# A change to a kernel

A Trainium2 kernel in Tile. Each change is traced through the code before it is run; then its result is given, and at the end why.

## The inputs

From the reference program:

~~~python
D_MODEL = 1024
BATCH = 1
SEQ = 512
DEPTH = 2
CHUNK = 64
HGRN_BLOCK = 16
SB_BLOCK = 128
N_EVEN = (DEPTH + 1) // 2
N_ODD = DEPTH // 2
A_HEADS = 4
A_DK = 128
A_DV = 128
A_QK = A_HEADS * A_DK
A_V = A_HEADS * A_DV
B_HEADS = 4
B_HD = 128
B_WIDTH = B_HEADS * B_HD
P_EVEN = 2 * A_QK + 2 * A_V + 3 * B_WIDTH
MIX_EVEN = A_V + B_WIDTH
C_HEADS = 8
C_DQK = 64
C_DV = 128
C_QK = C_HEADS * C_DQK
C_V = C_HEADS * C_DV
C_CONV = 4
P_ODD = 2 * C_QK + 2 * C_V + 2 * C_HEADS
FFN_DIM = 2816
FFN_CONV = 3
EPS = 1e-6
kernel_name = 'hybrid_hgrn2_stickbreak_mlstm_convglu'
_drawn_inputs = setup_inputs
def setup_inputs(seed: int = 0) -> dict:
    key = jax.random.key(seed)
    ks = jax.random.split(key, 24)
    def nrm(k, shape, scale):
        return jax.random.normal(k, shape, jnp.float32) * scale
    d = D_MODEL
    gate_b = jnp.concatenate([
        nrm(ks[13], (N_ODD, C_HEADS), 0.1),
        jnp.linspace(3.0, 6.0, C_HEADS, dtype=jnp.float32)[None, :] + nrm(ks[14], (N_ODD, C_HEADS), 0.1)], axis=-1)
    return {
        'x': nrm(ks[0], (BATCH, SEQ, d), 1.0),
        'c': nrm(ks[1], (BATCH, d), 1.0),
        'ada_w': nrm(ks[2], (DEPTH, d, 6 * d), 0.5 * d ** -0.5),
        'ada_b': nrm(ks[3], (DEPTH, 6 * d), 0.02),
        'norm_mix_g': 1.0 + nrm(ks[4], (DEPTH, d), 0.02),
        'norm_ffn_g': 1.0 + nrm(ks[5], (DEPTH, d), 0.02),
        'even_w_in': nrm(ks[6], (N_EVEN, d, P_EVEN), d ** -0.5),
        'even_w_out': nrm(ks[7], (N_EVEN, MIX_EVEN, d), MIX_EVEN ** -0.5),
        'hgrn_lb': nrm(ks[8], (N_EVEN, A_QK), 0.5),
        'hgrn_norm_g': 1.0 + nrm(ks[9], (N_EVEN, A_V), 0.02),
        'odd_w_in': nrm(ks[10], (N_ODD, d, P_ODD), d ** -0.5),
        'odd_conv_w': nrm(ks[11], (N_ODD, C_CONV, 2 * C_QK), C_CONV ** -0.5),
        'odd_conv_b': nrm(ks[12], (N_ODD, 2 * C_QK), 0.02),
        'odd_gate_b': gate_b,
        'odd_norm_g': 1.0 + nrm(ks[15], (N_ODD, C_V), 0.02),
        'odd_w_out': nrm(ks[16], (N_ODD, C_V, d), C_V ** -0.5),
        'ffn_w_in': nrm(ks[17], (DEPTH, d, 2 * FFN_DIM), d ** -0.5),
        'ffn_conv_w': nrm(ks[18], (DEPTH, FFN_CONV, FFN_DIM), FFN_CONV ** -0.5),
        'ffn_conv_b': nrm(ks[19], (DEPTH, FFN_DIM), 0.02),
        'ffn_w_out': nrm(ks[20], (DEPTH, FFN_DIM, d), FFN_DIM ** -0.5),
        'final_g': 1.0 + nrm(ks[21], (d,), 0.02),
    }
def setup_inputs(seed=0):
    import zlib
    import numpy as np
    out = dict(_drawn_inputs(seed))
    spreads = {}
    factors = {'norm_mix_g': 6.407,
     'norm_ffn_g': 6.259,
     'hgrn_norm_g': 8.0,
     'odd_conv_b': 64.0,
     'odd_norm_g': 200.0,
     'ffn_conv_b': 8.0,
     'final_g': 20.989}
    for name, (base, spread) in spreads.items():
        noise = np.random.default_rng([zlib.crc32(name.encode()), seed]).standard_normal(out[name].shape)
        drawn = base * np.exp(spread * noise) if base else spread * noise
        out[name] = jnp.asarray(drawn.astype(out[name].dtype))
    for name, factor in factors.items():
        out[name] = (out[name] * factor).astype(out[name].dtype)
    return out
~~~

## The kernel

This version passes the check below. Parts that the changes do not touch are left out, as marked.

~~~python
from contextlib import ExitStack, nullcontext
import concourse.bass as bass
import concourse.tile as tile
from concourse import mybir
from concourse.masks import make_identity
from concourse._compat import with_exitstack
F32 = mybir.dt.float32
F32R = mybir.dt.float32r
U8 = mybir.dt.uint8
AF = mybir.ActivationFunctionType
ALU = mybir.AluOpType
P = 128
D = 1024
T = 512
KD = D // P
NCH = T // P
F = 2816
NF = F // P
# ... lines 19 to 32 left out
class Weight:
    def __init__(self, name, index):
        self.name, self.index = name, index
    def __getitem__(self, key):
        rows, cols = key
        return self.name, self.index, rows.start or 0, rows.stop or D, cols.start, cols.stop
class Packer:
    def __init__(self):
        self.sets, self.size = {}, 0
    def place(self, srcs):
        key = tuple(srcs)
        if key not in self.sets:
            n = sum((r1 - r0) // P * (c1 - c0) for _, _, r0, r1, c0, c1 in key)
# ... lines 46 to 48 left out
    def fill(self, flat, arrays):
        for key, (o, n) in self.sets.items():
            to = flat[o:o + P * n].reshape(P, -1, sum(c1 - c0 for *_, c0, c1 in key))
            at = 0
            for name, i, r0, r1, c0, c1 in key:
                to[:, :, at:at + c1 - c0] = arrays[name][i, r0:r1, c0:c1].reshape(-1, P, c1 - c0).transpose(1, 0, 2)
                at += c1 - c0
@with_exitstack
def trunk(ctx: ExitStack, tc: tile.TileContext, packer, xT, par_d, masks_d, adaT, wflat, outT):
# ... lines 58 to 68 stand in the diff
    mxp = ctx.enter_context(tc.tile_pool(name="mxp", bufs=4, space=bass.MemoryType.PSUM))
    uid = [0]
    def nm(s):
        uid[0] += 1
        return f"{s}_{uid[0]}"
    def wt(name, shape=None, dt=F32):
        t = work.tile([P, 520], dt, tag="w", name=nm(name))
        if shape is None:
            return t[:, 0:T]
        n = 1
        for d in shape[1:]:
            n *= d
        t = t[:shape[0], 0:n]
        return t if len(shape) == 2 else t.rearrange("p (a b) -> p a b", a=shape[1])
    def ps_acc():
        return acc.tile([P, T], F32, tag="acc", name=nm("acc"))
    def ps_mx():
        return mxp.tile([P, T], F32, tag="mx", name=nm("mx"))
    def drain(gen, hooks=None):
        for i, _ in enumerate(gen):
            if hooks and i in hooks:
                hooks[i]()
    pin = tc.keep_in_program_order
# ... lines 92 to 98 left out
    def pc(name, i=0, n=1):
        o = PAR[name] + i
        return par[:, o:o + n]
# ... lines 102 to 113 left out
    cs = const.tile([P, KD], F32, name="cs")
    nc.scalar.activation(cs, pc("c", 0, 8), AF.Sigmoid)
    nc.vector.tensor_mul(cs, cs, pc("c", 0, 8))
    csb = const.tile([P, D], F32, name="csb")
    for i in range(2):
        ps = ps_mx()
        for j in range(4):
            nc.tensor.transpose(ps[:, j * P:(j + 1) * P], cs[:, i * 4 + j:i * 4 + j + 1].to_broadcast([P, P]), ident)
        pin(nc.vector.tensor_copy(csb[:, i * T:(i + 1) * T], ps))
    gains = const.tile([P, 12], F32, name="gains")
    nc.gpsimd.tensor_scalar(gains[:, 0:4], pc("hgrn_g", 0, 4), float(P) ** 0.5, None, op0=ALU.mult)
    nc.gpsimd.tensor_scalar(gains[:, 4:12], pc("onorm_g", 0, 8), float(P) ** 0.5, None, op0=ALU.mult)
    mod = const.tile([P, 96], F32, name="mod")
    affA = const.tile([P, 4, KD], F32, name="affA")
    def ada_load(layer, c, tile_):
        r0 = (layer * 48 + c) * P
        nc.sync.dma_start(tile_, adaT[r0:r0 + P, :])
    def ada_column(layer, c, tile_):
        o = layer * 48 + c
        return nc.vector.tensor_tensor_reduce(out=tile_, in0=tile_, in1=csb, scale=1.0, scalar=pc("ada_b", o),
                                       op0=ALU.mult, op1=ALU.add, accum_out=mod[:, o:o + 1])
# ... lines 135 to 141 stand in the diff
    def spread(gen, side, first, every):
        for i, n in enumerate(gen):
            if i >= first and (i - first) % every == 0:
                next(side, None)
            yield n
    def modc(layer, part, j):
        o = layer * 48 + part * 8 + j
        return mod[:, o:o + 1]
    def make_affine(layer, which, j0=0, n=KD):
        g = pc("mix_g" if which == 0 else "ffn_g", layer * 8 + j0, n)
        o = layer * 48 + (1 if which == 0 else 4) * 8 + j0
        i = layer * 2 + which
        return nc.vector.scalar_tensor_tensor(affA[:, i, j0:j0 + n], mod[:, o:o + n], 1.0, g, op0=ALU.add, op1=ALU.mult)
    def load(raw, srcs):
# ... lines 156 to 175 stand in the diff
        nc.tensor.matmul(out, ah, bh, start=start, stop=False)
# ... lines 177 to 183 stand in the diff
                ts = slice(hf * 256, hf * 256 + 256)
# ... lines 185 to 192 stand in the diff
            return
        for s in range(tiles):
# ... lines 195 to 215 stand in the diff
        def __init__(self, t0, n):
            self.t0, self.n, self.count = t0, n, 0
# ... lines 218 to 224 stand in the diff
                self.sum = s
            elif self.count < KD:
                if self.count == 2:
                    first, self.sum = self.sum, small.tile([P, 256], F32, tag="sqa", name=nm("sqa"), bufs=2)[:, :self.n]
                    nc.vector.tensor_add(self.sum, first, s)
                else:
                    nc.vector.tensor_add(self.sum, self.sum, s)
            else:
                self.last = s
        def ssq(self):
            self.ps = ssq_of((self.sum, self.last), self.n // P)
        def rstd(self):
            return rstd_of(self.ps, self.n // P)
    def ssq_of(parts, nt):
        ps = ps_mx()
        for i, s in enumerate(parts):
            with behind():
                for t in range(nt):
                    nc.tensor.matmul(ps[:, t:t + 1], s[:, t * P:(t + 1) * P], ones1, start=(i == 0 and t == 0),
                                     stop=(i == len(parts) - 1), skip_group_check=True)
        return ps
    def rstd_of(ps, nt):
        v = small.tile([P, NCH], F32, tag="nv", name=nm("nv"))[:, :nt]
        nc.scalar.activation(v, ps[:, 0:nt], AF.Identity, bias=eps_t, scale=1.0 / D)
        r = small.tile([P, NCH], F32, tag="nr", name=nm("nr"))[:, :nt]
        nc.gpsimd.tensor_tensor(r, v, mhalf[:, :nt], op=ALU.pow)
        rb = ps_mx()
        with behind():
            for t in range(nt):
                nc.tensor.transpose(rb[:, t * P:(t + 1) * P], r[:, t:t + 1].to_broadcast([P, P]), ident)
        return rb[:, :nt * P]
    class Handoff:
# ... lines 257 to 263 stand in the diff
                make_affine(self.layer, self.which)
# ... lines 265 to 271 stand in the diff
        i = layer * 2 + which
        for j in js:
            if h[j] is None:
# ... lines 275 to 285 stand in the diff
    def halves_out(w, row0, kn, acts, layer, which, hand, i0, i1, ksplit=None):
        cols = 512 if kn <= 4 else 256
        nb = cols // P
        n = D // cols
        held = {}
        hooks = hand.hooks(0, i0, i1)
        for hf in range(2):
            st = hand.st[hf] = Stat(hf * 256, 256)
# ... lines 294 to 301 stand in the diff
                    ranges = [range(ksplit), range(ksplit, kn)]
                for ks_ in ranges:
                    for s in range(nb):
                        if pss[s] is None:
                            pss[s] = ps_acc()[:, :256]
# ... lines 307 to 313 stand in the diff
                            continue
                        j = cb * nb + s
                        x_update(ps, layer, which, j, st.sl)
                        st.add(j)
                        if hf == 1 and done in hooks:
                            hooks[done]()
# ... lines 320 to 331 stand in the diff
        ssq = small.tile([P, NCH], F32, tag="hs", name=nm("hs"))
        for t in range(NCH):
            junk = small.tile([P, P], F32, tag="junk", name=nm("junk"), bufs=2)
            if scales is None:
                nc.scalar.activation(junk, ops_list[t], AF.Square, accum_out=ssq[:, t:t + 1])
            else:
                nc.scalar.activation(junk, ops_list[t], AF.Square, scale=scales[:, t:t + 1], accum_out=ssq[:, t:t + 1])
        r = small.tile([P, NCH], F32, tag="hr", name=nm("hr"))
        nc.gpsimd.tensor_scalar(r, ssq, P * EPS, None, op0=ALU.add)
        nc.gpsimd.tensor_tensor(r, r, mhalf, op=ALU.pow)
        return r
    def weave(chains, cover, width=2):
# ... lines 344 to 346 left out
        while active or pending:
            while len(active) < width and pending and pending[0][0]():
                active.append(pending.pop(0)[1]())
# ... lines 350 to 427 left out
        on = wt("on", [P, NCH, P])
# ... lines 429 to 440 left out
    def sb_head(hd, q, k, vb, out):
# ... lines 442 to 468 left out
        ops = ps_mx()
        hs = slice(hd * P, (hd + 1) * P)
        with behind():
            for kb in range(NCH):
                nc.tensor.matmul(ops[:, kb * P:], vb[kb][:, hs], AT[kb][:, kb * P:], start=(kb == 0), stop=(kb == NCH - 1),
                                 skip_group_check=True)
        hi = wt("obh", dt=F32R)
        lo = wt("obl", dt=F32R)
        nc.scalar.copy(hi, ops)
        nc.vector.tensor_sub(lo, ops, hi.bitcast(F32))
        out[4 + hd] = (hi, lo)
        yield 1
    def even_layer():
        w = even_w_in[0]
        h = [None] * KD
        va, vb = [None] * NCH, [None] * NCH
        qs, ks, ff, kk, qa, Qa = ([None] * 4 for _ in range(6))
        o = [None] * 8
        last_keep = [None]
        def keep(dst, i0, name):
            def sink(s, ps):
                dst[i0 + s] = wt(name)
                nc.scalar.copy(dst[i0 + s], ps)
                last_keep[0] = nc.cur_bb.bb.instructions[-1]
# ... lines 493 to 514 stand in the diff
        def w_lo(k):
            hi, lo, raw = ws[k, 0]
            pin(nc.vector.tensor_sub(lo, raw, hi.bitcast(F32)))
        def scaled(k, by):
            xs[k] = wt("xr")
            pin(nc.vector.tensor_mul(xs[k], x[k], by))
        def h_hi(k):
            h[k] = (wt("hh", dt=F32R), wt("hl", dt=F32R))
            a, sh = affA[:, 0, k:k + 1], modc(0, 0, k)
            pin(nc.scalar.activation(h[k][0], xs[k], AF.Identity, bias=sh, scale=a))
            gate[:] = [pin(nc.scalar.activation(xs[k], xs[k], AF.Identity, bias=sh, scale=a)).ins]
        def h_lo(k):
            pin(nc.vector.tensor_sub(h[k][1], xs[k], h[k][0].bitcast(F32)))
        def products(k):
            wh, wl, _ = ws[k, 0]
            for n, (act, wt_) in enumerate(((h[k][0], wh), (h[k][0], wl), (h[k][1], wh))):
                s0, s1 = (k == 0 and n == 0), (k == KD - 1 and n == 2)
                for i in range(NCH):
                    nc.tensor.matmul(vps[i], act[:, i * P:(i + 1) * P], wt_[:, 0:512], start=s0, stop=s1)
                for i in range(NHB):
                    nc.tensor.matmul(kps[i], wt_[:, 512 + i * P:512 + (i + 1) * P], act, start=s0, stop=s1)
# ... lines 536 to 539 left out
        for j in range(KD):
            sq = wt("sq")
# ... lines 542 to 548 left out
        ps = ssq_of(parts, NCH)
# ... lines 550 to 552 left out
        rb = wt("rb")
# ... lines 554 to 593 left out
        def q_sink(i0):
            def sink(s, ps):
                j = i0 + s
                q = wt("q")
                nc.scalar.copy(q, ps)
# ... lines 599 to 609 left out
            return sink
        lb = const.tile([P, 4], F32, name="lb")
        oml = const.tile([P, 4], F32, name="oml")
        le = small.tile([P, 4], F32, tag="le", name="le", bufs=1)
        lr = small.tile([P, 4], F32, tag="lr", name="lr", bufs=1)
        nc.vector.tensor_sub(le, pc("lb", 0, 4), pc("lb", 0, 4))
        with tc.issue_after(last_keep[0]):
            nc.scalar.activation(le, le, AF.Exp)
        nc.vector.reciprocal(lr, le)
# ... lines 619 to 625 stand in the diff
            gate.clear()
            yield from tm_block(w, 1024, h, keep(va, 0, "va"))
            yield from fm_piece(w, 512, h, f_sink(0))
            yield from fm_piece(w, 0, h, q_sink(0))
            yield from fm_piece(w, 1536, h, g_sink(0))
            yield from fm_piece(w, 768, h, f_sink(2))
            yield from fm_piece(w, 256, h, q_sink(2))
# ... lines 633 to 639 stand in the diff
                    lambda i=i: hgrn_head(i, qa[i], Qa[i], ff[i], kk[i], va, sgs, o)) for i in range(NHA)]
        weave(chains, cov)
        drain(cov)
        return o
# ... lines 644 to 650 stand in the diff
            hi, lo = (gw[:, :, p0 + o * 32:p0 + o * 32 + 8] for p0 in (0, 64))
            nc.vector.tensor_copy(hi, graw[:, :, o * 8:o * 8 + 8])
            nc.vector.tensor_sub(lo, graw[:, :, o * 8:o * 8 + 8], hi.bitcast(F32))
        gps = ps_acc()
        for part in range(2):
            for k in range(KD):
                nc.tensor.matmul(gps, gw[:, k, :], h[k][part], start=(part == k == 0),
                                 stop=(part == 1 and k == KD - 1))
        H = NHC
        ig = wt("ig", [H, T])
        fg = wt("fg", [H, T])
        o = PAR["gate_b"]
        e = wt("e", [H, T])
        for gt, p0 in ((fg, 32), (ig, 0)):
            nc.scalar.activation(gt, gps[p0:p0 + H, :], AF.Identity, bias=par[p0:p0 + H, o:o + 1])
            nc.scalar.copy(e, gps[64 + p0:64 + p0 + H, :])
# ... lines 667 to 669 left out
        nc.scalar.activation(e, e, AF.Ln, bias=1.0)
        nc.vector.scalar_tensor_tensor(fg, fg, 0.0, e, op0=ALU.min, op1=ALU.subtract)
        b = wt("b", [H, T])
        rmask = wt("rmask", [H, T])
# ... lines 674 to 676 left out
        A = [wt("A", [H, T]) for _ in range(NCH)]
# ... lines 678 to 681 left out
        for ct in range(NCH):
# ... lines 683 to 685 left out
            if ct + 1 < NCH:
# ... lines 687 to 689 left out
                src = base if ct == 0 else A[ct]
# ... lines 691 to 696 left out
    def gate_cols(rows):
# ... lines 698 to 708 left out
        with behind():
            for ct in range(NCH):
                for kb in range(ct + 1):
                    src = base if kb == ct else A[ct]
# ... lines 713 to 719 left out
        cols = const.tile([P, 144], F32, name="gcols")
# ... lines 721 to 724 left out
    def mlstm_head(hd, qk, va, gates, finish, before=None, pause=0):
# ... lines 726 to 729 left out
        cols, aidx, mo, eo = gates
# ... lines 731 to 744 left out
        for kb in range(NCH):
# ... lines 746 to 748 left out
            bs = slice(kb * P, (kb + 1) * P)
# ... lines 750 to 799 left out
    def odd_layer(hand):
# ... lines 801 to 812 left out
        def conv_sink(i0):
            def sink(s, ps):
# ... lines 815 to 817 left out
                for tap in range(3):
                    sh = 3 - tap
# ... lines 820 to 823 left out
        def silu(j):
# ... lines 825 to 827 left out
            src = cvs[j]
            parts = []
            low = wt("kl", dt=F32R) if j >= 4 else None
            for i in range(2):
                own, oth = slice(i * 64, i * 64 + 64), slice(64 - i * 64, 128 - i * 64)
                st = wt("stk", dt=F32R)
# ... lines 834 to 857 left out
        def open_gates(js):
            for j in js:
                if sig[j] is not None:
# ... lines 861 to 863 left out
            for j in js:
                if ys[j] is not None and o[j] is None:
                    finish(j, ys[j])
        drain(tm_block(w, 1024, h, v_sink(0)), hand.hooks(1, 8, 12))
        rows = odd_gates(h)
        drain(fm_piece(w, 0, h, conv_sink(0)))
        gates = []
        drain(fm_piece(w, 512, h, conv_sink(4)), {6: lambda: gates.extend(gate_cols(rows))})
# ... lines 872 to 874 left out
        silus(0, 4)
        befores = {1: lambda: silus(1, 5), 3: lambda: silus(2, 6), 4: lambda: open_gates(range(4)),
                   5: lambda: silus(3, 7)}
        def cover():
            yield from fm_piece(w, 2048, h, og_sink(0))
            yield from tm_block(w, 1536, h, v_sink(1))
            yield from fm_piece(w, 768, h, conv_sink(6))
            yield from fm_piece(w, 256, h, conv_sink(2))
            yield from fm_piece(w, 2304, h, og_sink(2))
# ... lines 884 to 890 stand in the diff
                need += [cvs[2], cvs[6]]
            elif i > 3:
                need += cvs + ogs[:4] + [ys[3] if o[3] is None else o[3]]
            return all(n is not None for n in need)
        chains = [(lambda i=i: ready(i),
                   lambda i=i: mlstm_head(i, qk, va, gates, finish, befores.get(i), 4 if i < 2 else 0)) for i in range(NHC)]
# ... lines 897 to 980 stand in the diff
    hand = Handoff(1, 1)
    drain(halves_out(odd_w_out[0], 512, 4, o[4:], 1, 0, hand, 1, 3, ksplit=3))
    class Final(Handoff):
        last = True
        def ssq(self, hf):
            self.st[hf].ssq()
        def mod(self, hf):
            st = self.st[hf]
            rb = st.rstd()
            for j0, j1 in ((0, 1), (1, 3), (3, 5), (5, 7), (7, 8)):
                t1 = wt("fin", [P, j1 - j0, st.n])
                for j in range(j0, j1):
                    nc.vector.scalar_tensor_tensor(t1[:, j - j0, :], x[j][:, st.sl], pc("final_g", j), rb,
# ... lines 994 to 1000 stand in the diff
    import numpy as _np
    import concourse.bacc as _bacc
    import concourse.tile as _tile
    from concourse import mybir as _mybir
    from concourse.bass_utils import run_bass_kernel_spmd as _run
    a = {k: _np.asarray(v) for k, v in inputs.items()}
    def cols(v):
        return _np.ascontiguousarray(v.reshape(-1, P).T)
    gb = _np.zeros((P, 1), _np.float32)
    gb[0:8, 0] = a["odd_gate_b"][0, 0:8]
    gb[32:40, 0] = a["odd_gate_b"][0, 8:16]
    par = _np.concatenate([
        cols(a["c"]), cols(a["ada_b"]), cols(a["norm_mix_g"]), cols(a["norm_ffn_g"]), cols(a["hgrn_lb"]),
        cols(a["hgrn_norm_g"]), cols(a["odd_conv_w"]), cols(a["odd_conv_b"]), cols(a["odd_norm_g"]),
        cols(a["final_g"]), cols(a["ffn_conv_w"]), cols(a["ffn_conv_b"]), gb], axis=1)
# ... lines 1016 to 1031 left out
    args = [nc.dram_tensor(k, v.shape, _mybir.dt.from_np(v.dtype), kind="ExternalInput").ap() for k, v in arrays.items()]
    args.append(nc.dram_tensor("outT", (D, T), _mybir.dt.float32, kind="ExternalOutput").ap())
# ... lines 1034 to 1038 left out
~~~

## The check

Each version is built for the chip and then run in the instruction-level simulator with its race detector on. The run must end, and the outputs must be finite and agree with the reference within bounds. A version can fail by a data race, a semaphore race, a deadlock, NaN or inf, wrong values, a read of memory that it has not written, or a refusal by the build. The simulator fills memory that was never written with NaN and refuses most reads of bytes that still belong to an earlier tile. Tile gives a tile its slot at its first write; tiles of one tag take their slots in the order in which the code first writes them, while other ready work may be reordered; a deadlock over slots is found when the kernel is built. The race detector takes semaphore waits and drains, with what follows from them, as order. Queue order serves between TensorE's matmuls and transposes, except in the row-tile case below; on another engine it does not order a compute instruction's write after an earlier compute instruction's read, whatever the distance. It also counts as data races, when nothing orders them, two engines on one PSUM bank and 32-partition quadrant, reads included; two matmuls from different row tiles of one tiling mode into one bank and quadrant; and two Pool instructions in which different Q7 cores both read or both write the same 16 partitions, the cores being counted from each operand's start partition. A wait on an engine's compute instruction covers its earlier compute instructions. Most reads of SBUF or PSUM bytes last written under another tensor's name are refused, padding included.

## Change 1, to the kernel above

~~~diff
--- before.py
+++ after.py
@@ -58,11 +58,10 @@
     nc = tc.nc
     even_w_in, even_w_out, odd_w_in, odd_w_out, ffn_w_in, ffn_w_out = (
         [Weight(name, i) for i in range(2)] for name in WEIGHTS)
-    NW, NR, NS, NA = 43, 2, 3, 3
+    NW, NR, NS, NQ, NX, NA = 42, 4, 10, 4, 3, 2
     const = ctx.enter_context(tc.tile_pool(name="const", bufs=1))
     work = ctx.enter_context(tc.tile_pool(name="work", bufs=NW))
     rawp = ctx.enter_context(tc.tile_pool(name="rawp", bufs=NR))
-    adap = ctx.enter_context(tc.tile_pool(name="adap", bufs=NA))
     wsp = ctx.enter_context(tc.tile_pool(name="wsp", bufs=NS))
     small = ctx.enter_context(tc.tile_pool(name="small", bufs=4))
     acc = ctx.enter_context(tc.tile_pool(name="acc", bufs=4, space=bass.MemoryType.PSUM))
@@ -135,7 +134,7 @@
     def ada_many(layer, chunks):
         for cb in chunks:
             for c in range(cb * 4, cb * 4 + 4):
-                r = adap.tile([P, D], F32, tag="ada", name=nm("adaraw"))
+                r = ada_tile("adaraw")
                 ada_load(layer, c, r)
                 pin(ada_column(layer, c, r))
                 yield 0
@@ -156,20 +155,42 @@
         o, n = packer.place(srcs)
         nc.sync.dma_start(raw, wflat[o:o + P * n].rearrange("(p n) -> p n", p=P))
     gate = []
-    def load_split(srcs, kn, cols, name="w"):
-        n = kn * cols
-        raw = rawp.tile([P, 2048], F32, tag="raw", name=nm(name + "raw"))[:, :n]
-        hi = wsp.tile([P, 2048], F32R, tag="wh", name=nm(name + "h"))[:, :n]
-        lo = wsp.tile([P, 2048], F32R, tag="wl", name=nm(name + "l"))[:, :n]
-        load(raw, srcs)
+    def raw_tile(name):
+        return rawp.tile([P, D], F32, tag="raw", name=nm(name))
+    def ada_tile(name):
+        return rawp.tile([P, D], F32, tag="ada", name=nm(name), bufs=NA)
+    def sum_tile(name):
+        return rawp.tile([P, D], F32, tag="sums", name=nm(name), bufs=NX)
+    def w_tiles(n, name):
+        if n <= T:
+            return tuple(wsp.tile([P, T], F32R, tag="wq", name=nm(name), bufs=NQ)[:, :n] for _ in range(2))
+        return tuple(wsp.tile([P, D], F32R, tag="ws", name=nm(name))[:, :n] for _ in range(2))
+    def split_w(src, name):
+        hi, lo = w_tiles(src.shape[1], name)
         with tc.issue_after(gate[0]) if gate else nullcontext():
-            nc.scalar.copy(hi, raw)
-        nc.vector.tensor_sub(lo, raw, hi.bitcast(F32))
-        return hi.rearrange("p (k c) -> p k c", k=kn), lo.rearrange("p (k c) -> p k c", k=kn)
+            nc.scalar.copy(hi, src)
+        nc.vector.tensor_sub(lo, src, hi.bitcast(F32))
+        return hi, lo
+    class Split:
+        def __init__(self, cols, ku, pieces):
+            self.cols, self.ku, self.pieces = cols, ku, pieces
+        def get(self, k, sl):
+            o = k % self.ku * self.cols
+            return tuple(t[:, o + sl.start:o + sl.stop] for t in self.pieces[k // self.ku])
+    def load_split(src, kn, cols, name="w"):
+        ku = D // cols
+        pieces = []
+        wname, i, r0, r1, c0, c1 = src
+        for k0 in range(0, kn, ku):
+            k1 = min(k0 + ku, kn)
+            raw = raw_tile(name + "raw")[:, :(k1 - k0) * cols]
+            load(raw, [(wname, i, r0 + k0 * P, r0 + k1 * P, c0, c1)])
+            pieces.append(split_w(raw, name))
+        return Split(cols, ku, pieces)
     def split_act(src, name):
         hi = wt(name + "h", dt=F32R)
         lo = wt(name + "l", dt=F32R)
-        nc.vector.tensor_copy(hi, src)
+        nc.scalar.copy(hi, src)
         nc.vector.tensor_sub(lo, src, hi.bitcast(F32))
         return hi, lo
     def mm3(out, ah, al, bh, bl, start, stop):
@@ -177,7 +198,7 @@
         nc.tensor.matmul(out, ah, bl, start=False, stop=False)
         nc.tensor.matmul(out, al, bh, start=False, stop=stop)
     def fm_piece(w, c0, h, sink, tiles=2, halves=False):
-        wh, wl = load_split([w[:, c0:c0 + tiles * P]], KD, tiles * P)
+        ws_ = load_split(w[:, c0:c0 + tiles * P], KD, tiles * P)
         pss = [ps_acc() for _ in range(tiles)] if halves else None
         if halves:
             for hf in range(2):
@@ -185,8 +206,7 @@
                 for s in range(tiles):
                     sl = slice(s * P, (s + 1) * P)
                     for k in range(KD):
-                        mm3(pss[s][:, ts], wh[:, k, sl], wl[:, k, sl], h[k][0][:, ts], h[k][1][:, ts],
-                            k == 0, k == KD - 1)
+                        mm3(pss[s][:, ts], *ws_.get(k, sl), h[k][0][:, ts], h[k][1][:, ts], k == 0, k == KD - 1)
                         yield 1
             for s in range(tiles):
                 sink(s, pss[s])
@@ -195,21 +215,20 @@
             ps = ps_acc()
             sl = slice(s * P, (s + 1) * P)
             for k in range(KD):
-                mm3(ps, wh[:, k, sl], wl[:, k, sl], h[k][0], h[k][1], k == 0, k == KD - 1)
+                mm3(ps, *ws_.get(k, sl), h[k][0], h[k][1], k == 0, k == KD - 1)
                 yield 1
             sink(s, ps)
     def tm_block(w, c0, h, sink):
-        a = load_split([w[0:512, c0:c0 + 512]], 4, 512)
-        b = load_split([w[512:1024, c0:c0 + 512]], 4, 512)
+        ws_ = load_split(w[:, c0:c0 + 512], KD, 512)
         for t in range(NCH):
             ps = ps_acc()
             ts = slice(t * P, (t + 1) * P)
             for k in range(KD):
-                wh, wl = a if k < 4 else b
+                wh, wl = ws_.get(k, slice(0, 512))
                 ah, al = h[k]
-                nc.tensor.matmul(ps, ah[:, ts], wh[:, k % 4, :], start=(k == 0), stop=False)
-                nc.tensor.matmul(ps, ah[:, ts], wl[:, k % 4, :], start=False, stop=False)
-                nc.tensor.matmul(ps, al[:, ts], wh[:, k % 4, :], start=False, stop=(k == KD - 1))
+                nc.tensor.matmul(ps, ah[:, ts], wh, start=(k == 0), stop=False)
+                nc.tensor.matmul(ps, ah[:, ts], wl, start=False, stop=False)
+                nc.tensor.matmul(ps, al[:, ts], wh, start=False, stop=(k == KD - 1))
                 yield 1
             sink(t, ps)
     class Stat:
@@ -218,7 +237,7 @@
             self.sl = slice(t0, t0 + n)
             self.sum = None
         def add(self, j):
-            s = small.tile([P, 256], F32, tag="sq", name=nm("sq"))[:, :self.n]
+            s = small.tile([P, 256], F32, tag="sq", name=nm("sq"), bufs=3)[:, :self.n]
             nc.scalar.activation(s, x[j][:, self.sl], AF.Square)
             self.count += 1
             if self.count == 1:
@@ -257,7 +276,8 @@
         last = False
         def __init__(self, layer, which):
             self.layer, self.which = layer, which
-            self.h = [None] * KD
+            self.h = [[None, None] for _ in range(KD)] if which else [None] * KD
+            self.full = [None] * KD
             self.st = [None, None]
         def ssq(self, hf):
             if hf == 0:
@@ -265,7 +285,10 @@
             self.st[hf].ssq()
         def mod(self, hf):
             st = self.st[hf]
-            modulate(self.layer, self.which, self.h, st.rstd(), st.sl)
+            if self.which == 0:
+                modulate(self.layer, self.which, self.h, st.rstd(), st.sl)
+            else:
+                modulate_halves(self.layer, self.h, self.full, st.rstd(), hf)
         def hooks(self, hf, i0, i1):
             return {i0: lambda: self.ssq(hf), i1: lambda: self.mod(hf)}
     def modulate(layer, which, h, rb, sl, js=range(KD)):
@@ -275,11 +298,25 @@
                 h[j] = (wt("hh", dt=F32R), wt("hl", dt=F32R))
             hi, lo = h[j][0][:, sl], h[j][1][:, sl]
             n = sl.stop - sl.start
-            t1 = small.tile([P, 256], F32, tag="t1", name=nm("t1"), bufs=3)[:, :n]
+            t1 = small.tile([P, 256], F32, tag="t1", name=nm("t1"), bufs=2)[:, :n]
             nc.vector.scalar_tensor_tensor(t1, x[j][:, sl], affA[:, i, j:j + 1], rb, op0=ALU.mult, op1=ALU.mult)
             sh = modc(layer, 0 if which == 0 else 3, j)
             nc.scalar.activation(hi, t1, AF.Identity, bias=sh)
             nc.vector.scalar_tensor_tensor(lo, t1, sh, hi.bitcast(F32), op0=ALU.add, op1=ALU.subtract)
+    def modulate_halves(layer, h, full, rb, hf):
+        i = layer * 2 + 1
+        sl = slice(hf * 256, hf * 256 + 256)
+        for j in range(KD):
+            if full[j] is None:
+                full[j] = wt("hfull")
+            t1 = full[j][:, sl]
+            nc.vector.scalar_tensor_tensor(t1, x[j][:, sl], affA[:, i, j:j + 1], rb, op0=ALU.mult, op1=ALU.mult)
+            sh = modc(layer, 3, j)
+            hl = wt("hhl", [P, 2, 256], dt=F32R)
+            hi, lo = h[j][hf] = hl[:, 0, :], hl[:, 1, :]
+            nc.scalar.activation(hi, t1, AF.Identity, bias=sh)
+            nc.scalar.activation(t1, t1, AF.Identity, bias=sh)
+            nc.vector.tensor_sub(lo, t1, hi.bitcast(F32))
     def x_update(ps, layer, which, j, sl=slice(0, T)):
         g = modc(layer, 2 if which == 0 else 5, j)
         nc.vector.scalar_tensor_tensor(x[j][:, sl], ps, g, x[j][:, sl], op0=ALU.mult, op1=ALU.add)
@@ -294,8 +331,7 @@
             done = 0
             for cb in (range(n) if hf == 0 else reversed(range(n))):
                 if hf == 0 or cb + 3 < n:
-                    held[cb] = load_split([w[row0:row0 + kn * P, cb * cols:(cb + 1) * cols]], kn, cols)
-                wh, wl = held[cb]
+                    held[cb] = load_split(w[row0:row0 + kn * P, cb * cols:(cb + 1) * cols], kn, cols)
                 pss = [None] * nb
                 ranges = [range(kn)]
                 if hf == 0 and cb == 0 and ksplit:
@@ -307,7 +343,7 @@
                         ps = pss[s]
                         cl = slice(s * P, (s + 1) * P)
                         for k in ks_:
-                            mm3(ps, wh[:, k, cl], wl[:, k, cl], acts[k][0][:, st.sl], acts[k][1][:, st.sl],
+                            mm3(ps, *held[cb].get(k, cl), acts[k][0][:, st.sl], acts[k][1][:, st.sl],
                                 k == 0, k == kn - 1)
                             yield 1
                         if ks_[-1] != kn - 1:
@@ -320,12 +356,12 @@
                         done += 1
     def partial_out(w, row0, kn, acts, layer, which):
         for cb in range(2):
-            wh, wl = load_split([w[row0:row0 + kn * P, cb * 512:(cb + 1) * 512]], kn, 512)
+            ws_ = load_split(w[row0:row0 + kn * P, cb * 512:(cb + 1) * 512], kn, 512)
             for s in range(4):
                 ps = ps_acc()
                 cl = slice(s * P, (s + 1) * P)
                 for k in range(kn):
-                    mm3(ps, wh[:, k, cl], wl[:, k, cl], acts[k][0], acts[k][1], k == 0, k == kn - 1)
+                    mm3(ps, *ws_.get(k, cl), acts[k][0], acts[k][1], k == 0, k == kn - 1)
                     yield 1
                 x_update(ps, layer, which, cb * 4 + s)
     def head_rstd(ops_list, scales=None):
@@ -493,22 +529,20 @@
             return sink
         ws, aq, xs = {}, {}, {}
         def w_load(k):
-            if k % 2 == 0:
-                ws[k] = [wsp.tile([P, 2048], F32R, tag=tag, name=nm("w0")) for tag in ("wh", "wl")]
-            hi, lo = (t[:, k % 2 * D:k % 2 * D + D] for t in ws[k - k % 2])
-            raw = adap.tile([P, D], F32, tag="ada", name=nm("wraw"))
+            hi, lo = w_tiles(D, "w0")
+            raw = ada_tile("wraw")
             rows = slice(k * P, (k + 1) * P)
             load(raw, [w[rows, 3072:3584], w[rows, 2560:3072]])
             ws[k, 0] = hi, lo, raw
         def ada_pair(k):
-            r = aq[k] = rawp.tile([P, 2048], F32, tag="raw", name=nm("adaraw"))
-            ada_load(0, 8 + k, r[:, 0:D])
-            ada_load(0, k, r[:, D:2 * D])
+            aq[k] = raw_tile("adaraw"), raw_tile("adaraw")
+            ada_load(0, 8 + k, aq[k][0])
+            ada_load(0, k, aq[k][1])
         def scale_of(k):
-            pin(ada_column(0, 8 + k, aq[k][:, 0:D]))
+            pin(ada_column(0, 8 + k, aq[k][0]))
             pin(make_affine(0, 0, k, 1))
         def shift_of(k):
-            pin(ada_column(0, k, aq[k][:, D:2 * D]))
+            pin(ada_column(0, k, aq[k][1]))
         def w_hi(k):
             hi, lo, raw = ws[k, 0]
             pin(nc.scalar.copy(hi, raw))
@@ -619,7 +653,7 @@
         nc.vector.tensor_mul(lr, lr, le)
         nc.vector.tensor_sub(lb, lr, lr)
         nc.vector.tensor_scalar(oml, lb, -1.0, 1.0, op0=ALU.mult, op1=ALU.add)
-        side = ada_many(0, range(4, 10))
+        side = ada_many(0, range(4, 12))
         def cover():
             yield from fm_piece(w, 2048, h, keep(qs, 0, "qb"))
             yield from fm_piece(w, 2304, h, keep(qs, 2, "qb"))
@@ -633,7 +667,7 @@
             yield from fm_piece(w, 1792, h, g_sink(2))
             drain(side)
             yield from partial_out(even_w_out[0], 512, 4, o[4:], 0, 0)
-        cov = spread(cover(), side, 40, 5)
+        cov = spread(cover(), side, 40, 4)
         chains = [(lambda i=i: qs[i] is not None and ks[i] is not None,
                    lambda i=i: sb_head(i, qs[i], ks[i], vb, o)) for i in range(NHB)]
         chains += [(lambda i=i: qa[i] is not None,
@@ -644,7 +678,7 @@
     def odd_gates(h):
         w = odd_w_in[0]
         graw = small.tile([P, 128], F32, tag="graw", name="graw", bufs=1).rearrange("p (k c) -> p k c", k=KD)
-        gw = wsp.tile([P, 2048], F32R, tag="wh", name="gw")[:, 0:1024].rearrange("p (k c) -> p k c", k=KD)
+        gw = w_tiles(D, "gw")[0].rearrange("p (k c) -> p k c", k=KD)
         load(graw.rearrange("p k c -> p (k c)"), [w[:, 3072:3088]])
         nc.vector.memset(gw.bitcast(F32), 0.0)
         for o in range(2):
@@ -884,7 +918,7 @@
             yield from fm_piece(w, 2560, h, og_sink(4))
             yield from fm_piece(w, 2816, h, og_sink(6))
             yield from partial_out(odd_w_out[0], 0, 4, o[:4], 1, 0)
-        cov = cover()
+        cov = spread(cover(), ada_many(1, range(6, 12)), 0, 5)
         def ready(i):
             need = [cvs[i // 2], cvs[4 + i // 2], va[3][i // 4]]
             if i == 3:
@@ -897,84 +931,195 @@
         weave(chains, cov)
         drain(cov)
         return o
+    ORDER = ("X1", "X5", "Y1", "Y5", "X6", "Y6", "X2", "X7", "Y2", "Y7", "X3", "X4", "Y3", "Y4")
+    PREPS = ("X1", "X5", "X7", "X4", "Y1", "Y5", "Y7", "Y4")
+    OUT_AT, LEAD, FETCH = 4, 8, 13
+    class Seven:
+        def __init__(self, w, c0, bs, name):
+            self.w, self.c0, self.bs, self.name = w, c0, bs, name
+            self.pieces = {}
+            self.ps = {}
+            self.v = [None, None]
+        def fetch(self):
+            self.raw = [raw_tile(self.name + "raw") for _ in range(2)]
+            for m in range(2):
+                load(self.raw[m], [self.w[:, self.c0 + m * P:self.c0 + (m + 1) * P]])
+        def prep(self, n):
+            (a11, a12), (a21, a22) = ((r[:, 0:T], r[:, T:D]) for r in self.raw)
+            if n == 1:
+                src, ns = self.raw[0], (1, 2)
+            elif n == 5:
+                src, ns = sum_tile(self.name + "s"), (5, 6)
+                self.s2 = src[:, T:D]
+                nc.vector.tensor_add(src[:, 0:T], a21, a22)
+                nc.vector.tensor_sub(self.s2, src[:, 0:T], a11)
+            elif n == 7:
+                src, ns = sum_tile(self.name + "s"), (7, 3)
+                nc.vector.tensor_sub(src[:, 0:T], a11, a21)
+                nc.vector.tensor_sub(src[:, T:D], a12, self.s2)
+            elif n == 4:
+                src, ns = a22, (4,)
+            else:
+                return
+            hi, lo = split_w(src, self.name)
+            for i, m in enumerate(ns):
+                self.pieces[m] = hi[:, i * T:(i + 1) * T], lo[:, i * T:(i + 1) * T]
+        def run(self, n):
+            r = {1: "a", 6: "a", 7: "a", 4: "a", 5: "b", 3: "b", 2: "c"}[n]
+            first = n in (1, 5, 2)
+            if first:
+                self.ps[r] = (ps_mx() if r == "c" else ps_acc())[:, :256]
+            ps = self.ps[r]
+            hi, lo = self.pieces.pop(n)
+            for kk in range(4):
+                ks = slice(kk * P, (kk + 1) * P)
+                bh, bl = self.bs[n][kk]
+                nc.tensor.matmul(ps, hi[:, ks], bh, start=first and kk == 0, stop=False, skip_group_check=True)
+                nc.tensor.matmul(ps, hi[:, ks], bl, start=False, stop=False, skip_group_check=True)
+                nc.tensor.matmul(ps, lo[:, ks], bh, start=False, stop=kk == 3, skip_group_check=True)
+            a = self.ps["a"]
+            if n == 1:
+                self.p = wt("pp", [P, 2, 256])
+                nc.scalar.copy(self.p[:, 0, :], a)
+            elif n == 5:
+                nc.scalar.copy(self.p[:, 1, :], ps)
+            elif n == 6:
+                self.u2 = wt("u2")[:, :256]
+                nc.scalar.copy(self.u2, a)
+            elif n == 2:
+                self.v[0] = wt("v")
+                nc.vector.tensor_add(self.v[0][:, 0:256], ps, self.p[:, 0, :])
+            elif n == 7:
+                self.v[1] = wt("v")
+                nc.vector.tensor_add(self.v[1][:, 256:512], a, self.p[:, 1, :])
+            elif n == 3:
+                nc.vector.tensor_add(self.v[0][:, 256:512], ps, self.u2)
+            else:
+                nc.scalar.copy(self.v[1][:, 0:256], a)
     def ffn(layer, hand, side, out):
         h = hand.h
         w = ffn_w_in[layer]
         wd = ffn_w_out[layer]
-        groups = ((0, 8), (8, 8), (16, 6))
+        groups = ((0, 6), (6, 4), (10, 4), (14, 4), (18, 4))
+        acts = []
         def take(n):
             for _ in range(n):
                 next(side, None)
-        def act_a(fi, aps):
+        def act_a(fi, a):
             c0t = wt("cv")
             o = layer * 66
-            nc.scalar.activation(c0t, aps, AF.Identity, bias=pc("fconv_b", layer * 22 + fi),
+            nc.scalar.activation(c0t, a, AF.Identity, bias=pc("fconv_b", layer * 22 + fi),
                                  scale=pc("fconv_w", o + 44 + fi))
-            nc.vector.scalar_tensor_tensor(c0t[:, 1:], aps[:, :T - 1], pc("fconv_w", o + 22 + fi),
+            nc.vector.scalar_tensor_tensor(c0t[:, 1:], a[:, :T - 1], pc("fconv_w", o + 22 + fi),
                                            c0t[:, 1:], op0=ALU.mult, op1=ALU.add)
-            nc.vector.scalar_tensor_tensor(c0t[:, 2:], aps[:, :T - 2], pc("fconv_w", o + fi),
+            nc.vector.scalar_tensor_tensor(c0t[:, 2:], a[:, :T - 2], pc("fconv_w", o + fi),
                                            c0t[:, 2:], op0=ALU.mult, op1=ALU.add)
             return c0t
-        def act_g(c0t, gps):
+        def act_g(c0t, g):
             nc.scalar.activation(c0t, c0t, AF.Gelu_apprx_tanh)
-            nc.vector.tensor_mul(c0t, c0t, gps)
-            return split_act(c0t, "act")
-        def mms(ps, wt_, sl, ts):
+            nc.vector.tensor_mul(c0t, c0t, g)
+            acts.append(split_act(c0t, "act"))
+        def half_products(ps, ws_, sl, hf):
             for k in range(KD):
-                mm3(ps[:, ts], wt_[0][:, k, sl], wt_[1][:, k, sl], h[k][0][:, ts], h[k][1][:, ts], k == 0, k == KD - 1)
+                mm3(ps[:, hf * 256:hf * 256 + 256], *ws_.get(k, sl), *h[k][hf], k == 0, k == KD - 1)
+                yield 1
         def first_half(pss, wa, wg):
             for hf in range(2):
-                ts = slice(hf * 256, hf * 256 + 256)
+                for s in range(2):
+                    for ps, ws_ in ((pss[s][0], wa), (pss[s][1], wg)):
+                        yield from half_products(ps, ws_, slice(s * P, (s + 1) * P), hf)
+        bs = {n: [None] * 4 for n in range(1, 8)}
+        def tokens_side(kk):
+            f0, f1 = hand.full[kk], hand.full[kk + 4]
+            b11, b12, b21, b22 = f0[:, 0:256], f0[:, 256:512], f1[:, 0:256], f1[:, 256:512]
+            u = wt("tu", [P, 2, 256])
+            v = wt("tv", [P, 2, 256])
+            nc.vector.tensor_sub(u[:, 0, :], b12, b11)
+            nc.vector.tensor_sub(v[:, 0, :], b22, b12)
+            nc.vector.tensor_sub(u[:, 1, :], b22, u[:, 0, :])
+            nc.vector.tensor_sub(v[:, 1, :], b21, u[:, 1, :])
+            for t, ns in ((u, (5, 6)), (v, (7, 4))):
+                hi = wt("th", [P, 2, 256], dt=F32R)
+                lo = wt("tl", [P, 2, 256], dt=F32R)
+                nc.scalar.copy(hi, t)
+                nc.vector.tensor_sub(lo, t, hi.bitcast(F32))
+                for i, n in enumerate(ns):
+                    bs[n][kk] = hi[:, i, :], lo[:, i, :]
+            bs[1][kk] = h[kk][0]
+            bs[2][kk] = h[kk + 4][0]
+            bs[3][kk] = h[kk + 4][1]
+        for f0 in (0, 2):
+            wa = load_split(w[:, f0 * P:f0 * P + 256], 8, 256, "wa")
+            wg = load_split(w[:, F + f0 * P:F + f0 * P + 256], 8, 256, "wg")
+            if f0 == 0:
+                pss = [(ps_acc(), ps_acc()) for _ in range(2)]
+                drain(first_half(pss, wa, wg), hand.hooks(1, 6, 15))
+                for s in range(2):
+                    act_g(act_a(s, pss[s][0]), pss[s][1])
+                    tokens_side(s)
+            else:
                 for s in range(2):
                     sl = slice(s * P, (s + 1) * P)
-                    for ps, wt_ in ((pss[s][0], wa), (pss[s][1], wg)):
-                        for k in range(KD):
-                            mm3(ps[:, ts], wt_[0][:, k, sl], wt_[1][:, k, sl], h[k][0][:, ts], h[k][1][:, ts],
-                                k == 0, k == KD - 1)
-                            yield 1
-        full = slice(0, T)
-        for gi, (f0, fn) in enumerate(groups):
-            acts = []
-            for fp in range(fn // 2):
-                c0 = (f0 + 2 * fp) * P
-                wa = load_split([w[:, c0:c0 + 256]], 8, 256, "wa")
-                wg = load_split([w[:, F + c0:F + c0 + 256]], 8, 256, "wg")
-                if gi == 0 and fp == 0:
-                    pss = [(ps_acc(), ps_acc()) for _ in range(2)]
-                    drain(first_half(pss, wa, wg), hand.hooks(1, 6, 15))
-                    for s in range(2):
-                        acts.append(act_g(act_a(f0 + s, pss[s][0]), pss[s][1]))
-                else:
-                    for s in range(2):
-                        sl = slice(s * P, (s + 1) * P)
-                        aps = ps_acc()
-                        mms(aps, wa, sl, full)
-                        take(1)
-                        c0t = act_a(f0 + 2 * fp + s, aps)
-                        gps = ps_acc()
-                        mms(gps, wg, sl, full)
-                        take(1)
-                        acts.append(act_g(c0t, gps))
-                take(1 if layer == 0 else 0)
-            if gi < 2:
-                for cb in range(4):
-                    wo = load_split([wd[f0 * P:(f0 + fn) * P, cb * 256:(cb + 1) * 256]], fn, 256, "wd")
+                    ps = ps_acc(), ps_acc()
+                    for i, ws_ in enumerate((wa, wg)):
+                        for hf in range(2):
+                            drain(half_products(ps[i], ws_, sl, hf))
+                    act_g(act_a(f0 + s, ps[0]), ps[1])
+                    tokens_side(f0 + s)
+            take(2)
+        jobs = []
+        def out_jobs(gi):
+            f0, fn = groups[gi]
+            for cb in range(4):
+                st = {}
+                def prep(cb=cb, st=st):
+                    st["w"] = load_split(wd[f0 * P:(f0 + fn) * P, cb * 256:(cb + 1) * 256], fn, 256, "wd")
+                def run(cb=cb, st=st):
                     for s in range(2):
                         sl = slice(s * P, (s + 1) * P)
                         ps = ps_mx()
                         for k in range(fn):
-                            mm3(ps, wo[0][:, k, sl], wo[1][:, k, sl], acts[k][0], acts[k][1], k == 0, k == fn - 1)
+                            mm3(ps, *st["w"].get(k, sl), *acts[f0 + k], k == 0, k == fn - 1)
                         x_update(ps, layer, 1, cb * 2 + s)
-            else:
-                drain(side)
-                drain(halves_out(wd, f0 * P, fn, acts, layer, 1, out, 0, 2))
+                jobs.append((None, prep, run, None))
+        def set_jobs(fi, outs):
+            blocks = {"X": Seven(w, fi * P, bs, "wa"), "Y": Seven(w, F + fi * P, bs, "wg")}
+            def post():
+                take(2)
+                for s in range(2):
+                    act_g(act_a(fi + s, blocks["X"].v[s]), blocks["Y"].v[s])
+            for i, name in enumerate(ORDER):
+                if i == OUT_AT and outs is not None:
+                    out_jobs(outs)
+                b, n = blocks[name[0]], int(name[1])
+                p = PREPS[i] if i < len(PREPS) else None
+                jobs.append((blocks[p[0]].fetch if p and p[1] == "1" else None,
+                             (lambda p=p: blocks[p[0]].prep(int(p[1]))) if p else None,
+                             lambda b=b, n=n: b.run(n), post if i == len(ORDER) - 1 else None))
+        for fi in range(4, NF, 2):
+            set_jobs(fi, {6: 0, 10: 1, 14: 2}.get(fi))
+        out_jobs(3)
+        nf = npr = 0
+        for j, (_, _, run, post) in enumerate(jobs):
+            while nf < min(j + FETCH, len(jobs)):
+                if jobs[nf][0]:
+                    jobs[nf][0]()
+                nf += 1
+            while npr < min(j + LEAD, len(jobs)):
+                if jobs[npr][1]:
+                    jobs[npr][1]()
+                npr += 1
+            run()
+            if post:
+                post()
+        drain(side)
+        drain(halves_out(wd, 18 * P, 4, acts[18:], layer, 1, out, 0, 2))
     HG_STEP, SB_STEP, ML_STEP, HG_T, SB_T, ML_T, ML_A = 2, 2, 3, 5, 2, 3, 4
     o = even_layer()
     hand = Handoff(0, 1)
     drain(halves_out(even_w_out[0], 0, 4, o[:4], 0, 0, hand, 2, 3))
     def side0():
-        yield from ada_many(0, (10, 11))
-        yield from ada_many(1, range(10))
+        yield from ada_many(1, range(6))
     nxt = Handoff(1, 0)
     ffn(0, hand, side0(), nxt)
     o = odd_layer(nxt)
@@ -994,7 +1139,7 @@
                                                    op0=ALU.mult, op1=ALU.mult)
                 nc.sync.dma_start(outT[j0 * P:j1 * P, st.sl].rearrange("(a p) t -> p a t", p=P), t1)
     fin = Final(0, 0)
-    ffn(1, hand, ada_many(1, (10, 11)), fin)
+    ffn(1, hand, iter(()), fin)
     fin.ssq(1)
     fin.mod(1)
 def kernel(**inputs):
~~~

### Trace

1. Hunks in order.
- Pools: `NW` 43 to 42. `adap` goes, and `rawp` now carries tags raw (4), ada (2) and sums (3), each `[P, D]`. `wsp` carries ws (10 of `[P, D]`) and wq (4 of `[P, T]`).
- `load_split` cuts a weight into pieces of at most 1024 columns and returns a `Split`. `split_act` makes its high part on ScalarE.
- `fm_piece`, `tm_block`, `halves_out` and `partial_out` index through `get`.
- Small tags: sq to 3, t1 to 2.
- `Handoff` with `which` 1 gets half tiles `hhl` and full tiles `hfull`, by `modulate_halves`.
- Even layer: `w_load`, `ada_pair` and side chunks 4..11. Odd layer: `gw`, and side chunks 6..11.
- `ffn` becomes `Seven` plus a job list.

2. Space. Per partition, the old buffers took 16384 + 12288 + 49152 = 77824 B. The new take 9·4096 + 10·4096 + 4·2048 = 86016 B. Work falls by 2080 and small by 2048, so the net is +4064 B. Const tiles are partly left out, so the total cannot be formed.

3. Is the product algebra right? Here A is the transposed weight in two row tiles by two K halves: `raw[m][:, 0:T]` holds k 0..3 and `[:, T:D]` holds k 4..7.
- Prep 5 makes S1 = a21+a22 and S2 = S1−a11. Prep 7 makes S3 = a11−a21 and S4 = a12−S2.
- Tokens: T1 = b12−b11, T2 = b22−T1, T3 = b22−b12, and `v[:, 1]` = b21−T2, the negative of the usual T4.
- Bank a gathers P1, +P6, +P7, then +a22(b21−T2), which is C21. After P7, adding P5 gives C22.
- Bank b gathers P5+P3, and adding `u2` = P1+P6 gives C12. Bank c plus P1 gives C11.
- The writes go to `v[1][:, 0:256]`, `v[1][:, 256:512]`, `v[0][:, 256:512]` and `v[0][:, 0:256]`. All four match, and both halves of each `v` are written before `act_a`.

4. PSUM bits. `start=first and kk == 0` is set only for products 1, 5 and 2, each the first in its own bank. Products 6, 7, 4 and 3 continue. The Trainium skill's PSUM page says last_mm changes nothing and that a synchronised read inside a group is allowed. Tile orders the ScalarE or VectorE read before the next matmul. Banks: Xa, Xb, Ya, Yb fill acc's four, and c and the out jobs use mx. X3 and X4 finish before the next set's X1, so acc rotates.

5. Does each product find its pieces? `while npr < min(j + LEAD, len(jobs))` covers entries to j+7. Without outs, run 0 follows all eight preps. With outs, Y1's prep sits at B+8 while run Y1 is job B+2, whose preps reach B+9. Y5's prep, at B+9, is covered for job B+3. Y7's prep at B+10 precedes run B+13. No key is missing.

6. Raw slots. X raws live to X4's prep, Y raws to Y4's. With no outs, the next X fetch is at j = 2, after preps to entry 8, so Y is finished. With outs, Y's fetch falls at j = B−4, when only X's two are held: four of four. Out loads come after X4's prep and use two slots. Sums: Y7's is the fourth, after X5's two readers, its split and prep X7. This closes.

7. ws slots, the tight place. Ten tiles are five pairs. Without outs, Y7's pair is sixth and waits for X6, which needs only X5's pieces; Y7 is needed later. With outs the order is X1, X5, X7, o0..o3, Y1, Y5, Y7. Is there a cycle, since run Y1 comes before run o0 in the code? X1, X5 and X7 hold three pairs, o0 and o1 two. The runs o0, o1 and o2 need only ready acts, mx banks and `x`. None reads a tile from Y1, and none is pinned. The scheduler may move them ahead, and each frees a pair for the next. For `fn` = 6 the second piece has 512 columns and goes to wq: X4 holds one pair and the o pieces rotate in the other, again freed by the o runs. No cycle.

8. Work slots. After `tokens_side` the standing tiles are 12 of `hhl` and 16 of `th`/`tl`: 28.
- First set (fi = 4): 8 act tiles, so 36. Temporaries at Y7 are pY, two u2 and four v: 7, total 43 against 42.
- Does v1Y wait for ever? X3's add, next in the code, writes v0X, already placed, reads u2X and frees it. It needs nothing of v1Y, and no new work tile stands between. It may run first.
- fi = 6: 28 + 12 acts + pX + pY = 42, then the outs free 12.
- fi = 12: four acts, peak 39.
- fi = 18: 43 again, freed the same way.
- fi = 20: 28 + 12 + 2 = 42 at Y1. After Y1, bs[1] goes (4), after Y6 eight more, after Y2 four, so Y7 fits.

In the post blocks the peak is 41. At `first_half` it is 8 `hfull` plus 16 `hhl`, with room.

9. Are all token operands written before reading? `hand.hooks(1, 6, 15)` fires within the first 32 yields, before `h[k][1]` is read. `tokens_side(s)` follows that drain, so both halves of `hfull` exist. `h[kk + 4]` is set for all eight j. Operands are SBUF at partition 0, with PSUM as the one second input.

10. Modulation columns. Even side: chunks 4..11 are drained before `partial_out`, giving layer 0 columns to 47. `side0` gives layer 1 columns 0..23, which reach the gate part 16..23; `ffn` drains it before `halves_out`. In the odd layer 24 steps at i = 0, 5, ..., 115 fit in 96 + 32 + 32 = 160 yields, so columns 24..47 are traced before `Handoff(1, 1)` uses them.

11. Stat with three sq buffers: the first half's `last`, plus s1 and s2 of the second half, make three. The add that reads s1 and s2 frees both before the next. `ssq(0)` then frees `last`. Enough.

12. `halves_out` now always has kn = 4: 512 columns, two blocks held, each two pieces, so 8 ws tiles of ten. `tm_block` also takes 8, and `fm_piece` 4. `gw` takes only its high tile; its unused twin is never written and so takes no slot. `acts[18:]` has four entries, and groups 0..3 cover 0..17.

13. Even layer start: wraw has two buffers where it had three, and the ws tiles hold five k where there were six. The call order of `w_load`, `w_hi` and `w_lo` is left out, with pins among them; printed lines show no cycle. `aq[k]` keeps two k in flight, as two double tiles did.

14. Weighing. No certain fault was found. The riskiest new access is the write of Y1's pieces in ws behind the out jobs' pieces, closed by `run` in `out_jobs`, which reads only `acts[f0 + k]` and its own weights, so it can go first. Next come the 43rd work tile, freed by X3, and the unseen even pipeline. If anything fails, a slot deadlock or lack of space at the build is the likelier way. The forecast is a pass.

Verdict before the run: it passes the check (chance of passing: 72 in 100).

### Result

The version passed the check. It also gave the right result on a Trainium2 chip.

## Why change 1 passed

A near version deadlocked:

~~~text
DeadlockException: Deadlock detected!
Tile waraw_643_3320 (needed by I-3322, InstDMACopy from kernel.py::156) is waiting for a slot of tag 'raw' of pool 'rawp' (bufs=4); all of that tag's slots are held by waraw_639_3312, waraw_640_3313, wgraw_641_3316, wgraw_642_3317.
Tile was_655_3346 (needed by I-3347, InstTensorTensor from kernel.py::957) is waiting for a slot of tag 'sums' of pool 'rawp' (bufs=2); all of that tag's slots are held by was_647_3328, wgs_652_3339.
Tile adaraw_771_4076 (needed by I-4077, InstDMACopy from kernel.py::129) is waiting for a slot of tag 'ada' of pool 'rawp' (bufs=2); all of that tag's slots are held by adaraw_709_3626, adaraw_710_3629.
[cut]
~~~

From that version to this one:

~~~diff
--- before.py
+++ after.py
@@ -59,5 +59,5 @@
     even_w_in, even_w_out, odd_w_in, odd_w_out, ffn_w_in, ffn_w_out = (
         [Weight(name, i) for i in range(2)] for name in WEIGHTS)
-    NW, NR, NS, NQ, NX, NA = 44, 4, 10, 4, 2, 2
+    NW, NR, NS, NQ, NX, NA = 42, 4, 10, 4, 3, 2
     const = ctx.enter_context(tc.tile_pool(name="const", bufs=1))
     work = ctx.enter_context(tc.tile_pool(name="work", bufs=NW))
@@ -933,5 +933,6 @@
         return o
     ORDER = ("X1", "X5", "Y1", "Y5", "X6", "Y6", "X2", "X7", "Y2", "Y7", "X3", "X4", "Y3", "Y4")
-    OUT_AT, LEAD, FETCH = 4, 8, 16
+    PREPS = ("X1", "X5", "X7", "X4", "Y1", "Y5", "Y7", "Y4")
+    OUT_AT, LEAD, FETCH = 4, 8, 13
     class Seven:
         def __init__(self, w, c0, bs, name):
@@ -1092,6 +1093,8 @@
                     out_jobs(outs)
                 b, n = blocks[name[0]], int(name[1])
-                jobs.append((b.fetch if i in (0, 2) else None, lambda b=b, n=n: b.prep(n), lambda b=b, n=n: b.run(n),
-                             post if i == len(ORDER) - 1 else None))
+                p = PREPS[i] if i < len(PREPS) else None
+                jobs.append((blocks[p[0]].fetch if p and p[1] == "1" else None,
+                             (lambda p=p: blocks[p[0]].prep(int(p[1]))) if p else None,
+                             lambda b=b, n=n: b.run(n), post if i == len(ORDER) - 1 else None))
         for fi in range(4, NF, 2):
             set_jobs(fi, {6: 0, 10: 1, 14: 2}.get(fi))
@@ -1104,5 +1107,6 @@
                 nf += 1
             while npr < min(j + LEAD, len(jobs)):
-                jobs[npr][1]()
+                if jobs[npr][1]:
+                    jobs[npr][1]()
                 npr += 1
             run()
~~~

The place most easily broken is the `sums` tag. Prep 5 leaves S2 in its tile as `self.s2 = src[:, T:D]`. Prep 7 must place a second tile, `src, ns = sum_tile(self.name + "s"), (7, 3)`, before `nc.vector.tensor_sub(src[:, T:D], a12, self.s2)` gives up the first.

In the near version the preps followed `ORDER`, so X5 and Y5 both came before X7. With `NX` = 2, `was_647` and `wgs_652` held both slots, and `was_655`, X7's (only preps 5 and 7 call `sum_tile`, and X5 has `was_647`), waited. X7 must run to free `was_647`, and Y7, queued behind it on the tag, must run to free `wgs_652`: a closed cycle by itself. The raw wait likely follows. `FETCH` = 16 asks for the next set's X tiles in trip 0, while prep X7 still has to read `waraw_639` and `waraw_640`. The ada wait is likely downstream.

The rule comes from the statement on Tile under "The check", that a tile takes its slot at its first write and tiles of one tag are first written in code order, and from the message's list of holders.

Here `PREPS` puts X7 directly after X5, and `NX` is 3. Of the first set's four tiles only the fourth, Y7's, must wait, and X5's tile frees once its split and X7 have read it. Either edit alone probably breaks the cycle; not run. `FETCH` = 13 delays the next X fetch until both blocks' preps are issued.

The trace in hindsight. Step 6 decided it: "Y7's is the fourth, after X5's two readers, its split and prep X7" closes the very tag that deadlocked in the near version; its raw fetch trips recount correctly.

Step 7 is false in "X6, which needs only X5's pieces": `run` also reads `bs[6]` and continues bank a, so X1 must have run. Step 14 is false in "reads only `acts[f0 + k]` and its own weights": `x_update` also reads `x[j]` and a `mod` column. Step 7's "need only ready acts, mx banks and `x`" leaves out the same `mod` column. None of these opens a cycle.

Step 13 rested on left-out lines. The result settles its doubt, the total space of step 2, and the 43rd work tile of step 8.

To carry over. When one pooled tile stays live until the step that allocates the next of its tag, and two such chains interleave, count the tiles held at each first write in code order against `bufs`.
